# A change to a kernel

A Trainium2 kernel in Tile. Each change is traced through the code before it is run; then its result is given, and at the end why.

## The reference

~~~python
import math
import jax, jax.numpy as jnp
from jax import lax
import numpy as np
D_MODEL = 2048
BATCH = 1
SEQ = 256
DEPTH = 1
D_RNN = 2048
RNN_BLOCKS = 16
RNN_BLOCK_W = D_RNN // RNN_BLOCKS
CONV_W = 4
LRU_C = 8.0
HEAD_DIM = 128
HEADS_PER_GROUP = 8
DILATED_GROUPS = ((128, 1), (512, 4), (2048, 16))
N_GROUPS = len(DILATED_GROUPS)
N_ATTN_HEADS = N_GROUPS * HEADS_PER_GROUP
D_QKV = N_ATTN_HEADS * HEAD_DIM
D_ATTN_OUT = HEADS_PER_GROUP * HEAD_DIM
ATTN_BLOCK = 128
ROPE_THETA = 500000.0
ROT_DIM = HEAD_DIM // 4
NORM_EPS = 1e-6
SPLIT_SIZES = (D_RNN, D_RNN, D_QKV, D_QKV, D_QKV, D_ATTN_OUT, D_MODEL, D_MODEL)
D_IN_TOTAL = 2 * D_RNN + 3 * D_QKV + D_ATTN_OUT + 2 * D_MODEL
kernel_name = "hybrid_rglru_dilated_attn_block"
def rms_norm(x, g):
    xf = x.astype(jnp.float32)
    y = xf * lax.rsqrt(jnp.mean(xf * xf, axis=-1, keepdims=True) + NORM_EPS)
    return (y * g.astype(jnp.float32)).astype(x.dtype)
def split_columns(p):
    offs, acc = [], 0
    for s in SPLIT_SIZES[:-1]:
        acc += s
        offs.append(acc)
    return jnp.split(p, offs, axis=-1)
def partial_rope(t, pos):
    half = ROT_DIM // 2
    inv = jnp.exp(-math.log(ROPE_THETA) * jnp.arange(half, dtype=jnp.float32) * (2.0 / ROT_DIM))
    ang = pos.astype(jnp.float32)[:, None] * inv[None, :]
    cos = jnp.cos(ang)[None, :, None, :]
    sin = jnp.sin(ang)[None, :, None, :]
    tr = t[..., :ROT_DIM].astype(jnp.float32)
    t1, t2 = tr[..., :half], tr[..., half:]
    rot = jnp.concatenate([t1 * cos - t2 * sin, t2 * cos + t1 * sin], axis=-1)
    return jnp.concatenate([rot.astype(t.dtype), t[..., ROT_DIM:]], axis=-1)
def rg_lru(u, conv_w, conv_b, w_rg, b_rg, w_ig, b_ig, lru_lambda):
    B, S, C = u.shape
    xc = lax.conv_general_dilated(
        u, conv_w[:, None, :].astype(u.dtype), window_strides=(1,), padding=[(CONV_W - 1, 0)],
        dimension_numbers=("NWC", "WIO", "NWC"), feature_group_count=C) + conv_b
    xb = xc.reshape(B, S, RNN_BLOCKS, RNN_BLOCK_W)
    r = jax.nn.sigmoid(jnp.einsum('bsnc,ncd->bsnd', xb, w_rg).reshape(B, S, C) + b_rg)
    i = jax.nn.sigmoid(jnp.einsum('bsnc,ncd->bsnd', xb, w_ig).reshape(B, S, C) + b_ig)
    log_a = -LRU_C * r.astype(jnp.float32) * jax.nn.softplus(-lru_lambda.astype(jnp.float32))
    a = jnp.exp(log_a)
    b = jnp.sqrt(-jnp.expm1(2.0 * log_a)) * (i * xc).astype(jnp.float32)
    def combine(left, right):
        a1, b1 = left
        a2, b2 = right
        return a1 * a2, a2 * b1 + b2
    _, h = lax.associative_scan(combine, (a, b), axis=1)
    return h.astype(u.dtype)
def dilated_group_attention(q, k, v, window, dilation):
    B, S, H, D = q.shape
    L = S // dilation
    steps = window // dilation
    n_blk = -(-L // ATTN_BLOCK)
    Lp = n_blk * ATTN_BLOCK
    def to_blocks(t):
        t = t.reshape(B, L, dilation, H, D).transpose(0, 2, 1, 3, 4)
        t = jnp.pad(t, ((0, 0), (0, 0), (0, Lp - L), (0, 0), (0, 0)))
        return t.reshape(B, dilation, n_blk, ATTN_BLOCK, H, D)
    def with_prev(t):
        prev = jnp.pad(t, ((0, 0), (0, 0), (1, 0), (0, 0), (0, 0), (0, 0)))[:, :, :-1]
        return jnp.concatenate([prev, t], axis=3)
    qb = to_blocks(q).astype(jnp.float32)
    kk = with_prev(to_blocks(k)).astype(jnp.float32)
    vv = with_prev(to_blocks(v)).astype(jnp.float32)
    s = jnp.einsum('brnqhd,brnkhd->brnhqk', qb, kk) * (D ** -0.5)
    qi = jnp.arange(ATTN_BLOCK)[:, None]
    kj = jnp.arange(2 * ATTN_BLOCK)[None, :]
    dist = qi + ATTN_BLOCK - kj
    key_pos = jnp.arange(n_blk)[:, None, None] * ATTN_BLOCK + kj[None] - ATTN_BLOCK
    valid = (dist >= 0)[None] & (dist <= steps)[None] & (key_pos >= 0)
    s = jnp.where(valid[None, None, :, None], s, -1e30)
    m = jnp.max(s, axis=-1)
    p = jnp.exp(s - m[..., None])
    l = jnp.sum(p, axis=-1)
    o = jnp.einsum('brnhqk,brnkhd->brnqhd', p, vv) / jnp.swapaxes(l, -1, -2)[..., None]
    log_den = jnp.swapaxes(m + jnp.log(l), -1, -2)
    def from_blocks(t):
        rest = t.shape[4:]
        t = t.reshape((B, dilation, Lp) + rest)[:, :, :L]
        t = jnp.moveaxis(t, 1, 2)
        return t.reshape((B, S) + rest)
    return from_blocks(o), from_blocks(log_den)
def setup_inputs(seed: int = 0) -> dict:
    key = jax.random.key(seed)
    ks = jax.random.split(key, 16)
    f32 = jnp.float32
    nrm = lambda k, shape, scale: jax.random.normal(k, shape, f32) * scale
    u = jax.random.uniform(ks[8], (DEPTH, D_RNN), f32, 0.9, 0.999)
    s = u ** (1.0 / LRU_C)
    lru_lambda = jnp.log(s) - jnp.log1p(-s)
    return {
        "x": jax.random.normal(ks[0], (BATCH, SEQ, D_MODEL), f32),
        "ln_pre_g": 1.0 + nrm(ks[1], (DEPTH, D_MODEL), 0.02),
        "w_in": nrm(ks[2], (DEPTH, D_MODEL, D_IN_TOTAL), D_MODEL ** -0.5),
        "conv_w": nrm(ks[3], (DEPTH, CONV_W, D_RNN), CONV_W ** -0.5),
        "conv_b": nrm(ks[4], (DEPTH, D_RNN), 0.02),
        "w_rg": nrm(ks[5], (DEPTH, RNN_BLOCKS, RNN_BLOCK_W, RNN_BLOCK_W), RNN_BLOCK_W ** -0.5),
        "b_rg": nrm(ks[6], (DEPTH, D_RNN), 0.02),
        "w_ig": nrm(ks[7], (DEPTH, RNN_BLOCKS, RNN_BLOCK_W, RNN_BLOCK_W), RNN_BLOCK_W ** -0.5),
        "b_ig": nrm(ks[9], (DEPTH, D_RNN), 0.02),
        "lru_lambda": lru_lambda,
        "w_rnn_out": nrm(ks[10], (DEPTH, D_RNN, D_MODEL), D_RNN ** -0.5),
        "w_attn_out": nrm(ks[11], (DEPTH, D_ATTN_OUT, D_MODEL), D_ATTN_OUT ** -0.5),
        "w_o": nrm(ks[12], (DEPTH, D_MODEL, D_MODEL), D_MODEL ** -0.5),
        "ln_post_g": 1.0 + nrm(ks[13], (DEPTH, D_MODEL), 0.02),
    }
def reference(x, ln_pre_g, w_in, conv_w, conv_b, w_rg, b_rg, w_ig, b_ig, lru_lambda,
              w_rnn_out, w_attn_out, w_o, ln_post_g):
    B, S, _ = x.shape
    pos = jnp.arange(S)
    for layer in range(DEPTH):
        h = rms_norm(x, ln_pre_g[layer])
        proj = jnp.einsum('bsd,de->bse', h, w_in[layer])
        rnn_x, rnn_gate, q, k, v, attn_gate, g_rnn, g_attn = split_columns(proj)
        hr = rg_lru(rnn_x, conv_w[layer], conv_b[layer], w_rg[layer], b_rg[layer],
                    w_ig[layer], b_ig[layer], lru_lambda[layer])
        y_rnn = jnp.einsum('bsc,cd->bsd', hr * jax.nn.silu(rnn_gate), w_rnn_out[layer])
        q = partial_rope(q.reshape(B, S, N_ATTN_HEADS, HEAD_DIM), pos)
        k = partial_rope(k.reshape(B, S, N_ATTN_HEADS, HEAD_DIM), pos)
        v = v.reshape(B, S, N_ATTN_HEADS, HEAD_DIM)
        q = q.reshape(B, S, N_GROUPS, HEADS_PER_GROUP, HEAD_DIM)
        k = k.reshape(B, S, N_GROUPS, HEADS_PER_GROUP, HEAD_DIM)
        v = v.reshape(B, S, N_GROUPS, HEADS_PER_GROUP, HEAD_DIM)
        outs, dens = [], []
        for g, (window, dilation) in enumerate(DILATED_GROUPS):
            o_g, d_g = dilated_group_attention(q[:, :, g], k[:, :, g], v[:, :, g], window, dilation)
            outs.append(o_g)
            dens.append(d_g)
        alpha = jax.nn.softmax(jnp.stack(dens, axis=0), axis=0)
        o = jnp.sum(alpha[..., None] * jnp.stack(outs, axis=0), axis=0)
        o = o.reshape(B, S, D_ATTN_OUT).astype(x.dtype)
        y_attn = jnp.einsum('bsc,cd->bsd', o * jax.nn.silu(attn_gate), w_attn_out[layer])
        merged = jax.nn.sigmoid(g_rnn) * y_rnn + jax.nn.sigmoid(g_attn) * y_attn
        y = jnp.einsum('bsd,de->bse', merged, w_o[layer])
        x = x + rms_norm(y, ln_post_g[layer])
    return x
_drawn_inputs = setup_inputs
def setup_inputs(seed=0):
    import zlib
    import numpy as np
    out = dict(_drawn_inputs(seed))
    spreads = {}
    factors = {'b_rg': 8.0, 'b_ig': 8.0, 'ln_post_g': 3.925}
    for name, (base, spread) in spreads.items():
        noise = np.random.default_rng([zlib.crc32(name.encode()), seed]).standard_normal(out[name].shape)
        drawn = base * np.exp(spread * noise) if base else spread * noise
        out[name] = __import__('jax').numpy.asarray(drawn.astype(out[name].dtype))
    for name, factor in factors.items():
        out[name] = (out[name] * factor).astype(out[name].dtype)
    return out
~~~

## The kernel

This version passes the check below.

~~~python
import math
from contextlib import ExitStack
import concourse.bass as bass
import concourse.tile as tile
from concourse import mybir
from concourse._compat import with_exitstack
F32 = mybir.dt.float32
F32R = mybir.dt.float32r
AF = mybir.ActivationFunctionType
ALU = mybir.AluOpType
AX = mybir.AxisListType
P = 128
D = 2048
S = 256
NK = D // P
GRP = 512
HD = 128
NH = 8
NG = 3
ROT = 32
EPS = 1e-6
SCALE = HD ** -0.5
OFF_RX = 0
OFF_RG = 2048
OFF_Q = 4096
OFF_K = OFF_Q + 3072
OFF_V = OFF_K + 3072
OFF_AG = OFF_V + 3072
OFF_GR = OFF_AG + 1024
OFF_GA = OFF_GR + 2048
CW, CB, BR, BI, LAM, GP = 0, 4, 5, 6, 7, 8
NPAR = 9
WARM = 15
AHEAD = 3
@with_exitstack
def hybrid_block(ctx: ExitStack, tc: tile.TileContext, x, xt, par, g_post, w_in, w_rg, w_ig,
                 w_rnn_out, w_attn_out, w_o, masks, trig, out):
    nc = tc.nc
    ctx.enter_context(tc.manual_schedule(engines={mybir.EngineType.SP, mybir.EngineType.PE, mybir.EngineType.Activation, mybir.EngineType.DVE,
                                          mybir.EngineType.Pool}))
    const = ctx.enter_context(tc.tile_pool(name="const", bufs=1))
    big = ctx.enter_context(tc.tile_pool(name="big", bufs=1))
    raw = ctx.enter_context(tc.tile_pool(name="raw", bufs=3))
    spl = ctx.enter_context(tc.tile_pool(name="spl", bufs=4))
    work = ctx.enter_context(tc.tile_pool(name="work", bufs=2))
    ps_acc = ctx.enter_context(tc.tile_pool(name="ps_acc", bufs=2, space=bass.MemoryType.PSUM))
    ps_aux = ctx.enter_context(tc.tile_pool(name="ps_aux", bufs=4, space=bass.MemoryType.PSUM))
    NBIG = 28
    def bigt(name, dt=F32):
        return big.tile([P, 1024], dt, name=name, tag="big", bufs=NBIG)
    def split(src, name, eng=None):
        h, l = bigt(f"{name}h", F32R), bigt(f"{name}l", F32R)
        nc.scalar.activation(h, src, AF.Copy)
        (eng or nc.vector).tensor_tensor(l, src, h.bitcast(F32), op=ALU.subtract)
        return h, l
    def turn(dst, srcs, name):
        tr = work.tile([P, 2, 4, P], F32, name=f"tr{name}", tag="turn")
        for t in range(2):
            nc.vector.transpose(tr[:, t].rearrange("p e n -> p (e n)"), srcs[t])
        d4 = dst.rearrange("p (t b n) -> p t b n", t=2, b=4)
        for b in range(4):
            yield 1.0
            for e in range(4):
                nc.sync.dma_start(d4[e * 32:(e + 1) * 32, :, b, :], tr[b * 32:(b + 1) * 32, :, e, :])
    def split_turned(t, name):
        h, l = bigt(f"{name}h", F32R), bigt(f"{name}l", F32R)
        src, h4, l4 = (a.rearrange(f"p ({o}) -> p u c i", u=8, c=4, i=32)
                       for a, o in ((t, "u c i"), (h, "c u i"), (l, "c u i")))
        nc.scalar.activation(h4, src, AF.Copy)
        nc.vector.tensor_tensor(l4, src, h4.bitcast(F32), op=ALU.subtract)
        return h, l
    jobs = []
    now = [0]
    def tick():
        now[0] += 1
        heavy = True
        for job in list(jobs):
            if job[0] <= now[0] and (heavy or job[2]):
                heavy = heavy and job[2]
                step(job)
    def step(job):
        try:
            d = next(job[1])
            job[2] = isinstance(d, float)
            job[0] = now[0] + int(d)
        except StopIteration:
            jobs.remove(job)
    def spawn(gen):
        job = [now[0], gen, False]
        jobs.append(job)
        step(job)
    def finish_jobs():
        while jobs:
            tick()
    ones = const.tile([P, P], F32, name="ones")
    nc.gpsimd.memset(ones, 1.0)
    warm = ps_aux.tile([P, GRP], F32, name="warm", tag="aux")
    for _ in range(WARM):
        nc.tensor.matmul(warm[:, 0:P], ones, ones, start=True, stop=True)
    par_sb = const.tile([P, NPAR, NK], F32, name="par_sb")
    xh, xl = [], []
    sq = [bigt("sq0"), bigt("sq1")]
    nc.sync.dma_start(par_sb, par)
    def load_x(q, n):
        t, h, l = bigt(f"xr{q}"), bigt(f"xh{q}", F32R), bigt(f"xl{q}", F32R)
        for k0 in range(0, 4, n):
            r0 = q * 512 + k0 * P
            nc.sync.dma_start(t[:, k0 * S:(k0 + n) * S].rearrange("p (k n) -> p k n", n=S),
                              xt[r0:r0 + n * P, :].rearrange("(k p) n -> p k n", p=P))
            yield
        for k in range(4):
            s = slice(k * S, (k + 1) * S)
            gk = par_sb[:, GP, q * 4 + k:q * 4 + k + 1]
            nc.scalar.activation(h[:, s], t[:, s], AF.Copy, scale=gk)
            nc.vector.scalar_tensor_tensor(l[:, s], t[:, s], gk, h[:, s].bitcast(F32), op0=ALU.mult, op1=ALU.subtract)
            xh.append(h[:, s])
            xl.append(l[:, s])
            if k == 3:
                nc.gpsimd.tensor_tensor(sq[min(q, 1)], t, t, op=ALU.mult)
                if q:
                    nc.gpsimd.tensor_tensor(sq[0], sq[0], sq[1], op=ALU.add)
            if (k + 1) % n == 0 or n == 4:
                yield
    plan = []
    for half in range(2):
        for g in range(NG):
            c0 = g * 1024 + half * GRP
            plan += [(w_in, OFF_Q + c0, NK, f"q{g}{half}"), (w_in, OFF_K + c0, NK, f"k{g}{half}")]
        plan += [(w_in, OFF_V + g * 1024 + half * GRP, NK, f"v{g}{half}") for g in range(NG)]
        plan.append((w_in, OFF_AG + half * GRP, NK, f"ag{half}"))
    plan += [(w_in, OFF_GA + j * GRP, NK, f"ga{j}") for j in range(4)]
    for j in range(4):
        plan += [(w_in, OFF_RX + j * GRP, NK, f"rx{j}"), (w_in, OFF_RG + j * GRP, NK, f"rg{j}")]
        if j < 2:
            plan += [(w_attn_out, jj * GRP, 8, f"ao{jj}") for jj in (2 * j, 2 * j + 1)]
        elif j == 2:
            plan.append((w_in, OFF_GR, NK, "gr0"))
    plan += [(w_in, OFF_GR + j * GRP, NK, f"gr{j}") for j in range(1, 4)]
    plan += [(w_rnn_out, j * GRP, NK, f"ro{j}") for j in range(4)]
    plan += [(w_o, j * GRP, range(3), f"o{j}") for j in range(2)] + [(w_o, j * GRP, [3], f"o{j}") for j in range(2)]
    plan += [(w_o, j * GRP, NK, f"o{j}") for j in range(2, 4)]
    def raw_stream():
        first = True
        for w, col0, nk, tag in plan:
            for kq in range(nk // 4) if isinstance(nk, int) else nk:
                t = raw.tile([P, 4, GRP], F32, name=f"raw_{tag}_{kq}", tag="raw")
                n = 4 if not first else 1 if kq == 0 else 2
                xs = load_x(kq, n) if first else iter(())
                for k0 in range(0, 4, n):
                    next(xs, None)
                    r0 = (kq * 4 + k0) * P
                    nc.sync.dma_start(t[:, k0:k0 + n, :], w[r0:r0 + n * P, col0:col0 + GRP]
                                      .rearrange("(k p) n -> p k n", p=P))
                yield tag, kq * 4, n, t, xs
            first = False
    def weight_stream():
        raws, queue = raw_stream(), []
        while True:
            while len(queue) < 3:
                r = next(raws, None)
                if r is None:
                    break
                queue.append(r)
            if not queue:
                return
            tag, kk0, n, t, xs = queue[0]
            for k in range(0, 4, 2):
                h = spl.tile([P, 2, GRP], F32R, name=f"wh_{tag}_{kk0 + k}", tag="wh")
                l = spl.tile([P, 2, GRP], F32R, name=f"wl_{tag}_{kk0 + k}", tag="wl")
                m = min(n, 2)
                for i in range(0, 2, m):
                    next(xs, None)
                    src = t[:, k + i:k + i + m, :]
                    nc.scalar.activation(h[:, i:i + m, :], src, AF.Copy)
                    nc.vector.tensor_tensor(l[:, i:i + m, :], src, h[:, i:i + m, :].bitcast(F32), op=ALU.subtract)
                if k == 2:
                    queue.pop(0)
                    for r in raws:
                        queue.append(r)
                        break
                yield tag, kk0 + k, [(h[:, kk, :], l[:, kk, :]) for kk in range(2)]
    stream = weight_stream()
    ready = []
    def next_pair(tag):
        while len(ready) <= AHEAD:
            p = next(stream, None)
            if p is None:
                break
            ready.append(p)
        p = ready.pop(0)
        assert p[0] == tag
        return p[1], p[2]
    def mm_tok(acc, t, k, lh, ll, wh, wl, nk):
        ts = slice(t * P, (t + 1) * P)
        acc = acc[t] if isinstance(acc, list) else acc[:, t, :]
        nc.tensor.matmul(acc, lh[k][:, ts], wh, start=(k == 0), stop=False)
        nc.tensor.matmul(acc, lh[k][:, ts], wl, start=False, stop=False)
        nc.tensor.matmul(acc, ll[k][:, ts], wh, start=False, stop=(k == nk - 1))
    def proj_tok(lh, ll, nk, tag, acc=None, steps=None):
        if acc is None:
            acc = ps_acc.tile([P, 2, GRP], F32, name=f"acc_{tag}", tag="acc")
        for _ in range(steps or nk // 2):
            k0, pair = next_pair(tag)
            for kk, (wh, wl) in enumerate(pair):
                for t in range(2):
                    mm_tok(acc, t, k0 + kk, lh, ll, wh, wl, nk)
            tick()
        return acc
    def proj_chan(tag):
        acc = ps_acc.tile([P, 4, S], F32, name=f"acc_{tag}", tag="acc")
        for _ in range(NK // 2):
            k0, pair = next_pair(tag)
            for kk, (wh, wl) in enumerate(pair):
                k = k0 + kk
                for c in range(4):
                    cs = slice(c * P, (c + 1) * P)
                    nc.tensor.matmul(acc[:, c, :], wh[:, cs], xh[k], start=(k == 0 and c % 2 == 0),
                                     stop=False, skip_group_check=True)
                    nc.tensor.matmul(acc[:, c, :], wh[:, cs], xl[k], start=False, stop=False,
                                     skip_group_check=True)
                    nc.tensor.matmul(acc[:, c, :], wl[:, cs], xh[k], start=False, stop=(k == NK - 1),
                                     skip_group_check=True)
            tick()
        return acc
    mask_sb = const.tile([P, 2, GRP], F32, name="mask_sb")
    trig_sb = const.tile([P, 2, 2, ROT], F32, name="trig_sb")
    rstd = const.tile([P, 2], F32, name="rstd")
    rstd_bc = const.tile([P, S], F32, name="rstd_bc")
    def norm_stats(kind, acc):
        s = sq[0]
        nc.gpsimd.tensor_tensor(s[:, 0:512], s[:, 0:512], s[:, 512:1024], op=ALU.add)
        nc.gpsimd.tensor_tensor(s[:, 0:256], s[:, 0:256], s[:, 256:512], op=ALU.add)
        yield 5
        pb = ps_aux.tile([P, 512], F32, name="pb", tag="aux")
        nc.tensor.matmul(pb[:, 0:S], ones, s[:, 0:S], start=True, stop=True)
        for t in range(2):
            nc.tensor.matmul(pb[:, S + t:S + t + 1], s[:, t * P:(t + 1) * P], ones[:, 0:1], start=False, stop=True,
                             skip_group_check=True)
        for dst, src in ((rstd_bc, pb[:, 0:S]), (rstd, pb[:, S:S + 2])):
            nc.vector.tensor_scalar(dst, src, 1.0 / D, EPS, op0=ALU.mult, op1=ALU.add)
        for dst in (rstd_bc, rstd):
            nc.scalar.activation(dst, dst, AF.Sqrt)
            nc.vector.reciprocal(dst, dst)
        yield 1
        yield from qk_group(kind, 0, 0, acc)
    sp = const.tile([P, 4, NK], F32, name="sp")
    def softplus():
        lam = par_sb[:, LAM, :]
        e, z, z2, acc = (sp[:, i, :] for i in range(4))
        yield 3
        nc.vector.tensor_scalar(z, lam, -1.0, None, op0=ALU.mult)
        nc.vector.tensor_tensor(z, z, lam, op=ALU.max)
        nc.scalar.activation(e, z, AF.Exp, scale=-1.0)
        yield 1
        nc.vector.tensor_scalar(z, e, 2.0, None, op0=ALU.add)
        nc.vector.reciprocal(z, z)
        nc.vector.tensor_tensor(z, z, e, op=ALU.mult)
        nc.vector.tensor_tensor(z2, z, z, op=ALU.mult)
        nc.vector.tensor_scalar(acc, z2, 1.0 / 19, 1.0 / 17, op0=ALU.mult, op1=ALU.add)
        for n in (15, 13, 11, 9, 7, 5, 3, 1):
            nc.vector.tensor_tensor(acc, acc, z2, op=ALU.mult)
            nc.vector.tensor_scalar(acc, acc, 1.0 / n, None, op0=ALU.add)
            if n % 4 == 3:
                yield 2
        nc.vector.tensor_tensor(acc, acc, z, op=ALU.mult)
        nc.vector.tensor_scalar(e, lam, -1.0, 0.0, op0=ALU.mult, op1=ALU.max)
        nc.vector.scalar_tensor_tensor(e, acc, 2.0, e, op0=ALU.mult, op1=ALU.add)
        nc.vector.tensor_scalar(e, e, -8.0, None, op0=ALU.mult)
    def natural(ap):
        return ap.rearrange("p (l q r) -> p r q l", l=16, q=4, r=4)
    def classes(ap):
        return ap.rearrange("p (r q l) -> p r q l", l=16, q=4, r=4)
    hsv = {}
    def load_gates(j):
        gw = bigt(f"gw{j}")
        for i, w in enumerate((w_rg, w_ig)):
            nc.sync.dma_start(gw[:, i * 512:(i + 1) * 512].rearrange("p (n d) -> p n d", d=P),
                              w[j * 4:j * 4 + 4].rearrange("n c d -> c n d"))
        return gw
    def rnn_front(j, acc, gw, nsp):
        u, xc = bigt(f"u{j}"), bigt(f"xc{j}")
        for c in range(4):
            cs = slice(c * S, (c + 1) * S)
            nc.vector.tensor_tensor(natural(u[:, cs]), classes(acc[:, c, :]), classes(rstd_bc), op=ALU.mult)
        gwh, gwl = split(gw, f"gw{j}", nc.gpsimd)
        for c in range(4):
            yield 1
            n, c0 = j * 4 + c, c * S
            def pp(i):
                return par_sb[:, i, n:n + 1]
            nc.gpsimd.tensor_scalar(xc[:, c0:c0 + S], u[:, c0:c0 + S], pp(CW + 3), pp(CB), op0=ALU.mult, op1=ALU.add)
            for back in (1, 2, 3):
                nc.vector.scalar_tensor_tensor(xc[:, c0 + back:c0 + S], u[:, c0:c0 + S - back], pp(CW + 3 - back),
                                               xc[:, c0 + back:c0 + S], op0=ALU.mult, op1=ALU.add)
        yield 1
        xch, xcl = split(xc, f"xc{j}")
        yield 2
        rt, it = bigt(f"rt{j}"), bigt(f"it{j}")
        for c in range(4):
            if c:
                yield 1
            n = j * 4 + c
            cs = slice(c * S, (c + 1) * S)
            pg = ps_aux.tile([P, 2, S], F32, name=f"pg{n}", tag="aux")
            for i in range(2):
                ws = slice((i * 4 + c) * P, (i * 4 + c + 1) * P)
                nc.tensor.matmul(pg[:, i, :], gwh[:, ws], xch[:, cs], start=(i == 0), stop=False, skip_group_check=True)
                nc.tensor.matmul(pg[:, i, :], gwh[:, ws], xcl[:, cs], start=False, stop=False, skip_group_check=True)
                nc.tensor.matmul(pg[:, i, :], gwl[:, ws], xch[:, cs], start=False, stop=True, skip_group_check=True)
            nc.scalar.activation(rt[:, cs], pg[:, 0, :], AF.Sigmoid, bias=par_sb[:, BR, n:n + 1])
            nc.scalar.activation(it[:, cs], pg[:, 1, :], AF.Sigmoid, bias=par_sb[:, BI, n:n + 1])
        nc.gpsimd.tensor_tensor(it, it, xc, op=ALU.mult)
        yield 1
        a, th = bigt(f"a{j}"), bigt(f"th{j}")
        for c in range(4):
            if c == 2:
                yield 2
            n = j * 4 + c
            cs = slice(c * S, (c + 1) * S)
            nc.scalar.activation(a[:, cs], rt[:, cs], AF.Exp, scale=nsp[:, n:n + 1])
            nc.scalar.activation(th[:, cs], rt[:, cs], AF.Tanh, scale=nsp[:, n:n + 1])
        nc.gpsimd.tensor_tensor(rt, a, a, op=ALU.mult)
        yield 2
        nc.vector.scalar_tensor_tensor(th, rt, 1.0, th, op0=ALU.add, op1=ALU.mult)
        yield 1
        nc.scalar.activation(th, th, AF.Sqrt, scale=-1.0)
        yield 2
        nc.vector.tensor_tensor(it, it, th, op=ALU.mult)
        yield 1
        h = bigt(f"h{j}")
        hsv[j] = h
        for c in range(4):
            cs = slice(c * S, (c + 1) * S)
            nc.vector.tensor_tensor_scan(h[:, cs], a[:, cs], it[:, cs], 0.0, ALU.mult, ALU.add)
    rnn_h, rnn_l = {}, {}
    def rnn_back(j, acc):
        z = bigt(f"z{j}")
        z4 = z.rearrange("p (c n) -> p c n", n=S)
        nc.vector.tensor_tensor(z4, acc, rstd_bc.unsqueeze(1).to_broadcast([P, 4, S]), op=ALU.mult)
        sg = bigt(f"sg{j}")
        nc.scalar.activation(sg, z, AF.Sigmoid)
        nc.gpsimd.tensor_tensor(z, z, sg, op=ALU.mult)
        yield 2
        while j not in hsv:
            yield 1
        yield 1
        for c in range(4):
            cs = slice(c * S, (c + 1) * S)
            nc.vector.tensor_tensor(classes(z[:, cs]), classes(z[:, cs]), natural(hsv[j][:, cs]), op=ALU.mult)
        yield 1
        h, l = split(z, f"rn{j}", nc.gpsimd)
        for c in range(4):
            rnn_h[j * 4 + c] = h[:, c * S:(c + 1) * S]
            rnn_l[j * 4 + c] = l[:, c * S:(c + 1) * S]
    qkv = {}
    def qk_group(kind, g, half, acc):
        tr = bigt(f"{kind}T{g}{half}")
        hf = ROT // 2
        rs = []
        for t in range(2):
            if t:
                yield 1
            r = work.tile([P, 4, 4, 32], F32, name=f"{kind}r{g}{half}{t}", tag="rope")
            nc.scalar.activation(r.rearrange("p e h j -> p h e j"), acc[:, t, :].rearrange("p (h e j) -> p h e j", h=4, e=4),
                                 AF.Copy, scale=rstd[:, t:t + 1])
            m = work.tile([P, 2, 4, ROT], F32, name=f"{kind}m{g}{half}{t}", tag="ropem")
            rot = r[:, 0]
            cosb = trig_sb[:, t, 0, :].unsqueeze(1).to_broadcast([P, 4, ROT])
            nc.vector.tensor_tensor(m[:, 0], rot, cosb, op=ALU.mult)
            for o in range(2):
                sn = trig_sb[:, t, 1, o * hf:(o + 1) * hf].unsqueeze(1).to_broadcast([P, 4, hf])
                nc.vector.tensor_tensor(m[:, 1, :, o * hf:(o + 1) * hf], rot[:, :, (1 - o) * hf:(2 - o) * hf], sn,
                                        op=ALU.mult)
            nc.vector.tensor_tensor(rot, m[:, 0], m[:, 1], op=ALU.add)
            rs.append(r.rearrange("p e h j -> p (e h j)"))
        yield from turn(tr, rs, f"{kind}{g}{half}")
        yield 3
        if g == 0:
            qkv[kind, g, half] = tuple(a.rearrange("p (c n) -> p c n", c=4) for a in split_turned(tr, f"{kind}s{half}"))
        elif kind == "q":
            q = bigt(f"qc{g}{half}")
            nc.gpsimd.tensor_copy(q.rearrange("p (h u i) -> p u h i", h=4, u=8), tr.rearrange("p (u h i) -> p u h i", u=8, h=4))
            qkv[kind, g, half] = q.rearrange("p (h n) -> p h n", h=4)
        else:
            qkv[kind, g, half] = tr.rearrange("p (t b h i) -> p t b h i", t=2, b=4, h=4)
    def v_group(g, half, acc):
        v = bigt(f"v{g}{half}")
        v4 = v.rearrange("p (t h d) -> p t h d", t=2, d=HD)
        for t in range(2):
            nc.scalar.activation(v4[:, t].rearrange("p h d -> p (h d)"), acc[:, t, :], AF.Copy,
                                 scale=rstd[:, t:t + 1])
        qkv["v", g, half] = v4
    sgate = {}
    def attn_gate(half, acc):
        z = bigt(f"agz{half}")
        sg = bigt(f"ags{half}")
        z3, s3 = (a.rearrange("p (t n) -> p t n", n=GRP) for a in (z, sg))
        for t in range(2):
            nc.scalar.activation(z3[:, t], acc[:, t, :], AF.Copy, scale=rstd[:, t:t + 1])
            nc.scalar.activation(s3[:, t], acc[:, t, :], AF.Sigmoid, scale=rstd[:, t:t + 1])
        nc.vector.tensor_tensor(z, z, sg, op=ALU.mult)
        sgate[half] = z3
    prob, rden = {}, {}
    def scores(half, hh):
        h = half * 4 + hh
        rden[h] = const.tile([P, 2, 4], F32, name=f"rd{h}")
        (qh, ql), (kh, kl) = qkv["q", 0, half], qkv["k", 0, half]
        exs = []
        for t in range(2):
            if t:
                yield 1
            ts = slice(t * P, (t + 1) * P)
            st = rden[h][:, t]
            ss = ps_aux.tile([P, GRP], F32, name=f"ss{h}{t}", tag="aux")
            nc.tensor.matmul(ss[:, :S], qh[:, hh, ts], kh[:, hh, :], start=True, stop=False)
            nc.tensor.matmul(ss[:, :S], qh[:, hh, ts], kl[:, hh, :], start=False, stop=False)
            nc.tensor.matmul(ss[:, :S], ql[:, hh, ts], kh[:, hh, :], start=False, stop=True)
            for g in (1, 2):
                nc.tensor.matmul(ss[:, (g + 1) * P:(g + 2) * P], qkv["q", g, half][:, hh, ts],
                                 qkv["k", g, half][:, t, :, hh, :], start=True, stop=True)
            sm = work.tile([P, GRP], F32, name=f"sm{h}{t}", tag="sm")
            nc.vector.tensor_tensor_reduce(out=sm, in0=ss, in1=mask_sb[:, t], scale=1.0, scalar=-3e38, op0=ALU.add,
                                           op1=ALU.max, accum_out=st[:, 0:1])
            nc.vector.tensor_scalar(st[:, 1:2], st[:, 0:1], -SCALE, None, op0=ALU.mult)
            ex = work.tile([P, GRP], F32, name=f"ex{h}{t}", tag="ex")
            nc.scalar.activation(ex.rearrange("p (e c j) -> p c e j", e=4, c=4),
                                 sm.rearrange("p (c e j) -> p c e j", c=4, e=4),
                                 AF.Exp, bias=st[:, 1:2], scale=SCALE, accum_out=st[:, 2:3])
            exs.append(ex)
        yield 1
        nc.vector.reciprocal(rden[h][:, :, 3:4], rden[h][:, :, 2:3])
        pt = bigt(f"pt{h}")
        yield from turn(pt, exs, f"p{h}")
        yield 3
        prob[h] = bigt(f"pr{h}").rearrange("p (t c n) -> p t c n", t=2, c=4)
        for t in range(2):
            nc.gpsimd.tensor_copy(prob[h][:, t].rearrange("p c (b i) -> p b c i", b=4),
                                  pt[:, t * GRP:(t + 1) * GRP].rearrange("p (b c i) -> p b c i", b=4, c=4))
    aoh, aol = {}, {}
    og = {}
    def weighted(half, hh):
        h = half * 4 + hh
        if hh == 0:
            og[half] = [work.tile([P, 4, 4, 32], F32, name=f"og{half}{t}", tag="og") for t in range(2)]
        oo = ps_aux.tile([P, GRP], F32, name=f"oo{h}", tag="aux")
        for t in range(2):
            ts = slice(t * P, (t + 1) * P)
            for c, (g, kt) in enumerate(((0, 0), (0, 1), (1, t), (2, t))):
                nc.tensor.matmul(oo[:, ts], prob[h][:, t, c, :], qkv["v", g, half][:, kt, hh, :],
                                 start=(c == 0 and t == 0), stop=(c == 3), skip_group_check=True)
        for t in range(2):
            ts = slice(t * P, (t + 1) * P)
            nc.vector.scalar_tensor_tensor(og[half][t][:, :, hh, :], oo[:, ts].rearrange("p (e j) -> p e j", e=4),
                                           rden[h][:, t, 3:4],
                                           sgate[half][:, t, hh * HD:(hh + 1) * HD].rearrange("p (e j) -> p e j", e=4),
                                           op0=ALU.mult, op1=ALU.mult)
        if hh == 3:
            yield 1
            ot = bigt(f"ot{half}")
            yield from turn(ot, [o.rearrange("p e h j -> p (e h j)") for o in og[half]], f"o{half}")
            yield 3
            h, l = split_turned(ot, f"at{half}")
            for c in range(4):
                aoh[half * 4 + c], aol[half * 4 + c] = (a[:, c * S:(c + 1) * S] for a in (h, l))
    def after(n, gen):
        yield n
        yield from gen
    for half in range(2):
        for g in range(NG):
            if half == 0 and g == 0:
                spawn(norm_stats("q", proj_tok(xh, xl, NK, "q00")))
                nc.sync.dma_start(trig_sb, trig)
                nc.sync.dma_start(mask_sb, masks)
                spawn(qk_group("k", g, half, proj_tok(xh, xl, NK, "k00")))
            else:
                spawn(qk_group("q", g, half, proj_tok(xh, xl, NK, f"q{g}{half}")))
                spawn(qk_group("k", g, half, proj_tok(xh, xl, NK, f"k{g}{half}")))
        for hh in range(4):
            spawn(after(9, scores(half, hh)))
        for g in range(NG):
            v_group(g, half, proj_tok(xh, xl, NK, f"v{g}{half}"))
        attn_gate(half, proj_tok(xh, xl, NK, f"ag{half}"))
        for hh in range(4):
            spawn(after(2, weighted(half, hh)))
    def gate(j, nm):
        acc = proj_tok(xh, xl, NK, f"{nm}{j}")
        s = bigt(f"{nm}{j}").rearrange("p (t n) -> p t n", n=GRP)
        for t in range(2):
            nc.scalar.activation(s[:, t], acc[:, t, :], AF.Sigmoid, scale=rstd[:, t:t + 1])
        return s
    nsp = sp[:, 0, :]
    spawn(after(2, softplus()))
    ya = [gate(j, "ga") for j in range(4)]
    finish_jobs()
    def y_attn(j):
        acc = proj_tok(aoh, aol, 8, f"ao{j}")
        for t in range(2):
            nc.vector.tensor_tensor(ya[j][:, t], acc[:, t, :], ya[j][:, t], op=ALU.mult)
    gr = []
    for j in range(4):
        gw = load_gates(j)
        spawn(rnn_front(j, proj_chan(f"rx{j}"), gw, nsp))
        spawn(rnn_back(j, proj_chan(f"rg{j}")))
        if j < 2:
            y_attn(2 * j)
            y_attn(2 * j + 1)
        elif j == 2:
            gr.append(gate(0, "gr"))
    for j in range(1, 4):
        gr.append(gate(j, "gr"))
    finish_jobs()
    mh, ml = {}, {}
    def merge(j, acc):
        m3, mt, ms = gr[j], bigt(f"mt{j}"), []
        for t in range(2):
            if t:
                yield 1
            nc.vector.tensor_tensor(m3[:, t], acc[:, t, :], m3[:, t], op=ALU.mult)
            m = work.tile([P, GRP], F32, name=f"m{j}{t}", tag="ex")
            nc.vector.tensor_tensor(m.rearrange("p (e c j) -> p c e j", e=4, c=4), *(
                a[:, t].rearrange("p (c e j) -> p c e j", c=4, e=4) for a in (m3, ya[j])), op=ALU.add)
            ms.append(m)
        yield from turn(mt, ms, f"m{j}")
        yield 3
        h, l = split_turned(mt, f"m{j}")
        for c in range(4):
            mh[j * 4 + c], ml[j * 4 + c] = (a[:, c * S:(c + 1) * S] for a in (h, l))
    gp = [bigt(f"gp{i}") for i in range(2)]
    xres = [[bigt(f"xres{t}{i}") for i in range(2)] for t in range(2)]
    def load_last():
        for i in range(2):
            nc.sync.dma_start(gp[i], g_post[i * 1024:(i + 1) * 1024].partition_broadcast(P))
            yield 5
        for t in range(2):
            for i in range(2):
                nc.sync.dma_start(xres[t][i], x[t * P:(t + 1) * P, i * 1024:(i + 1) * 1024])
                yield 4
    for j in range(4):
        spawn(merge(j, proj_tok(rnn_h, rnn_l, NK, f"ro{j}")))
    spawn(after(2, load_last()))
    y = [[bigt(f"y{t}{i}") for i in range(2)] for t in range(2)]
    fin = const.tile([P, 2, 8], F32, name="fin")
    eps = const.tile([P, 1], F32, name="eps")
    nc.gpsimd.memset(eps, EPS)
    def square(j, t, acc):
        s2 = work.tile([P, GRP], F32, name=f"sq{j}{t}", tag="sm")
        nc.scalar.activation(s2, acc, AF.Square, accum_out=fin[:, t, j:j + 1])
    def gain(j, t, acc):
        cs = slice((j % 2) * GRP, (j % 2 + 1) * GRP)
        nc.vector.tensor_tensor(y[t][j // 2][:, cs], acc, gp[j // 2][:, cs], op=ALU.mult)
    def last(t, acc):
        f = fin[:, t]
        square(3, t, acc)
        nc.vector.tensor_scalar(f[:, 5:6], f[:, 3:4], f[:, 4:5], 1.0 / D, op0=ALU.add, op1=ALU.mult)
        nc.scalar.activation(f[:, 6:7], f[:, 5:6], AF.Sqrt, bias=eps)
        gain(3, t, acc)
        nc.vector.reciprocal(f[:, 7:8], f[:, 6:7])
        for j in (1, 0, 2, 3):
            cs = slice((j % 2) * GRP, (j % 2 + 1) * GRP)
            yj, xj = y[t][j // 2][:, cs], xres[t][j // 2][:, cs]
            if j == 0:
                nc.scalar.activation(yj, yj, AF.Copy, scale=f[:, 7:8])
                nc.gpsimd.tensor_tensor(yj, yj, xj, op=ALU.add)
            else:
                nc.vector.scalar_tensor_tensor(yj, yj, f[:, 7:8], xj, op0=ALU.mult, op1=ALU.add)
        for j in (1, 2, 0, 3):
            cs = slice((j % 2) * GRP, (j % 2 + 1) * GRP)
            nc.sync.dma_start(out[t * P:(t + 1) * P, j * GRP:(j + 1) * GRP], y[t][j // 2][:, cs])
    accs = [proj_tok(mh, ml, NK, f"o{j}", steps=6) for j in range(2)]
    for j in range(3):
        acc = proj_tok(mh, ml, NK, f"o{j}", *((accs[j], 2) if j < 2 else ()))
        for t in range(2):
            square(j, t, acc[:, t, :])
            gain(j, t, acc[:, t, :])
    finish_jobs()
    for t in range(2):
        nc.vector.tensor_reduce(fin[:, t, 4:5], fin[:, t, 0:3], axis=AX.X, op=ALU.add)
    acc = [ps_aux.tile([P, GRP], F32, name=f"acc_o3{t}", tag="aux") for t in range(2)]
    held = []
    for i in range(NK // 2):
        k0, pair = next_pair("o3")
        if i < NK // 4:
            for kk, (wh, wl) in enumerate(pair):
                for t in range(2):
                    mm_tok(acc, t, k0 + kk, mh, ml, wh, wl, NK)
        else:
            held.append((k0, pair))
    for t in range(2):
        for k0, pair in held:
            for kk, (wh, wl) in enumerate(pair):
                mm_tok(acc, t, k0 + kk, mh, ml, wh, wl, NK)
        last(t, acc[t])
_INS = ["x", "xt", "par", "g_post", "w_in", "w_rg", "w_ig", "w_rnn_out", "w_attn_out", "w_o", "masks", "trig"]
def _constants():
    import numpy as np
    n = np.arange(S)
    tok = (n // 64) + 4 * ((n % 64) // 16) + 16 * (n % 16)
    masks = np.full((2, P, GRP), -1e30, np.float32)
    for t in range(2):
        q = tok[t * P:(t + 1) * P][:, None]
        own = tok[t * P:(t + 1) * P][None, :]
        d0 = q - tok[None, :]
        d1 = q - own
        masks[t, :, :S][(d0 >= 0) & (d0 <= 128)] = 0.0
        masks[t, :, S:S + P][(d1 >= 0) & (d1 % 4 == 0) & (d1 <= 512)] = 0.0
        masks[t, :, S + P:][(d1 >= 0) & (d1 % 16 == 0) & (d1 <= 2048)] = 0.0
    half = ROT // 2
    inv = np.exp(np.float32(-math.log(500000.0)) * np.arange(half, dtype=np.float32) * np.float32(2.0 / ROT))
    ang = tok.astype(np.float32)[:, None] * inv[None, :].astype(np.float32)
    cos, sin = np.cos(ang), np.sin(ang)
    trig = np.stack([np.concatenate([cos, cos], 1), np.concatenate([-sin, sin], 1)], 1).astype(np.float32)
    trig = trig.reshape(2, P, 2, ROT).transpose(1, 0, 2, 3)
    return np.ascontiguousarray(masks.transpose(1, 0, 2)), np.ascontiguousarray(trig)
def kernel(x, ln_pre_g, w_in, conv_w, conv_b, w_rg, b_rg, w_ig, b_ig, lru_lambda,
           w_rnn_out, w_attn_out, w_o, ln_post_g):
    import numpy as np
    import concourse.bacc as bacc
    from concourse.bass_utils import run_bass_kernel_spmd as run
    x = np.asarray(x)
    xp = np.ascontiguousarray(x[0].reshape(16, 4, 4, D).transpose(2, 1, 0, 3).reshape(S, D))
    rows = [np.asarray(conv_w)[0], np.asarray(conv_b), np.asarray(b_rg), np.asarray(b_ig),
            np.asarray(lru_lambda), np.asarray(ln_pre_g)]
    par = np.concatenate(rows, 0).reshape(NPAR, NK, P).transpose(2, 0, 1)
    masks, trig = _constants()
    given = {
        "x": xp, "xt": xp.T, "par": par, "g_post": np.asarray(ln_post_g)[0], "w_in": np.asarray(w_in)[0],
        "w_rg": np.asarray(w_rg)[0], "w_ig": np.asarray(w_ig)[0], "w_rnn_out": np.asarray(w_rnn_out)[0],
        "w_attn_out": np.asarray(w_attn_out)[0], "w_o": np.asarray(w_o)[0], "masks": masks, "trig": trig,
    }
    nc = bacc.Bacc("TRN2", target_bir_lowering=False, num_devices=1)
    arrays, args = {}, []
    for name in _INS:
        a = np.ascontiguousarray(given[name])
        arrays[f"in_{name}_dram"] = a
        args.append(nc.dram_tensor(f"in_{name}_dram", a.shape, mybir.dt.from_np(a.dtype), kind="ExternalInput").ap())
    args.append(nc.dram_tensor("out_0_dram", (S, D), F32, kind="ExternalOutput").ap())
    with tile.TileContext(nc, schedule_with_timeline_sim=True) as tc:
        hybrid_block(tc, *args)
    r = run(nc, [arrays], core_ids=[0])
    got = r.results[0]["out_0_dram"]
    return np.ascontiguousarray(got.reshape(4, 4, 16, D).transpose(2, 1, 0, 3)).reshape(1, S, D)
~~~

## The check

Each version is built for the chip and then run in the instruction-level simulator with its race detector on. The run must end, and the outputs must be finite and agree with the reference within bounds. A version can fail by a data race, a semaphore race, a deadlock, NaN or inf, wrong values, a read of memory that it has not written, or a refusal by the build. The simulator fills memory that was never written with NaN and refuses most reads of bytes that still belong to an earlier tile. Tile gives a tile its slot at its first write; tiles of one tag take their slots in the order in which the code first writes them, while other ready work may be reordered; a deadlock over slots is found when the kernel is built. The race detector takes semaphore waits and drains, with what follows from them, as order. Queue order serves between TensorE's matmuls and transposes, except in the row-tile case below; on another engine it does not order a compute instruction's write after an earlier compute instruction's read, whatever the distance. It also counts as data races, when nothing orders them, two engines on one PSUM bank and 32-partition quadrant, reads included; two matmuls from different row tiles of one tiling mode into one bank and quadrant; and two Pool instructions in which different Q7 cores both read or both write the same 16 partitions, the cores being counted from each operand's start partition. A wait on an engine's compute instruction covers its earlier compute instructions. Most reads of SBUF or PSUM bytes last written under another tensor's name are refused, padding included.

## Change 1, to the kernel above

~~~diff
--- before.py
+++ after.py
@@ -30,7 +30,7 @@
 OFF_GA = OFF_GR + 2048
 CW, CB, BR, BI, LAM, GP = 0, 4, 5, 6, 7, 8
 NPAR = 9
-WARM = 15
+WARM = 11
 AHEAD = 3
 @with_exitstack
 def hybrid_block(ctx: ExitStack, tc: tile.TileContext, x, xt, par, g_post, w_in, w_rg, w_ig,
@@ -94,15 +94,18 @@
             tick()
     ones = const.tile([P, P], F32, name="ones")
     nc.gpsimd.memset(ones, 1.0)
+    first = const.tile([P, 1], F32, name="first")
+    nc.scalar.activation(first, ones[:, 0:1], AF.Copy)
     warm = ps_aux.tile([P, GRP], F32, name="warm", tag="aux")
     for _ in range(WARM):
         nc.tensor.matmul(warm[:, 0:P], ones, ones, start=True, stop=True)
     par_sb = const.tile([P, NPAR, NK], F32, name="par_sb")
     xh, xl = [], []
     sq = [bigt("sq0"), bigt("sq1")]
-    nc.sync.dma_start(par_sb, par)
     def load_x(q, n):
         t, h, l = bigt(f"xr{q}"), bigt(f"xh{q}", F32R), bigt(f"xl{q}", F32R)
+        if q == 0:
+            nc.sync.dma_start(par_sb, par)
         for k0 in range(0, 4, n):
             r0 = q * 512 + k0 * P
             nc.sync.dma_start(t[:, k0 * S:(k0 + n) * S].rearrange("p (k n) -> p k n", n=S),
@@ -147,10 +150,13 @@
                 n = 4 if not first else 1 if kq == 0 else 2
                 xs = load_x(kq, n) if first else iter(())
                 for k0 in range(0, 4, n):
-                    next(xs, None)
+                    if n > 1:
+                        next(xs, None)
                     r0 = (kq * 4 + k0) * P
                     nc.sync.dma_start(t[:, k0:k0 + n, :], w[r0:r0 + n * P, col0:col0 + GRP]
                                       .rearrange("(k p) n -> p k n", p=P))
+                    if n == 1:
+                        next(xs)
                 yield tag, kq * 4, n, t, xs
             first = False
     def weight_stream():
@@ -169,10 +175,13 @@
                 l = spl.tile([P, 2, GRP], F32R, name=f"wl_{tag}_{kk0 + k}", tag="wl")
                 m = min(n, 2)
                 for i in range(0, 2, m):
-                    next(xs, None)
+                    if m == 2:
+                        next(xs, None)
                     src = t[:, k + i:k + i + m, :]
                     nc.scalar.activation(h[:, i:i + m, :], src, AF.Copy)
                     nc.vector.tensor_tensor(l[:, i:i + m, :], src, h[:, i:i + m, :].bitcast(F32), op=ALU.subtract)
+                    if m == 1:
+                        next(xs)
                 if k == 2:
                     queue.pop(0)
                     for r in raws:
@@ -374,7 +383,7 @@
             nc.vector.tensor_tensor(rot, m[:, 0], m[:, 1], op=ALU.add)
             rs.append(r.rearrange("p e h j -> p (e h j)"))
         yield from turn(tr, rs, f"{kind}{g}{half}")
-        yield 3
+        yield 5
         if g == 0:
             qkv[kind, g, half] = tuple(a.rearrange("p (c n) -> p c n", c=4) for a in split_turned(tr, f"{kind}s{half}"))
         elif kind == "q":
@@ -403,6 +412,8 @@
     prob, rden = {}, {}
     def scores(half, hh):
         h = half * 4 + hh
+        while ("k", 2, half) not in qkv or ("q", 2, half) not in qkv:
+            yield 1
         rden[h] = const.tile([P, 2, 4], F32, name=f"rd{h}")
         (qh, ql), (kh, kl) = qkv["q", 0, half], qkv["k", 0, half]
         exs = []
@@ -476,7 +487,7 @@
                 spawn(qk_group("q", g, half, proj_tok(xh, xl, NK, f"q{g}{half}")))
                 spawn(qk_group("k", g, half, proj_tok(xh, xl, NK, f"k{g}{half}")))
         for hh in range(4):
-            spawn(after(9, scores(half, hh)))
+            spawn(after(3, scores(half, hh)))
         for g in range(NG):
             v_group(g, half, proj_tok(xh, xl, NK, f"v{g}{half}"))
         attn_gate(half, proj_tok(xh, xl, NK, f"ag{half}"))
@@ -540,8 +551,6 @@
     spawn(after(2, load_last()))
     y = [[bigt(f"y{t}{i}") for i in range(2)] for t in range(2)]
     fin = const.tile([P, 2, 8], F32, name="fin")
-    eps = const.tile([P, 1], F32, name="eps")
-    nc.gpsimd.memset(eps, EPS)
     def square(j, t, acc):
         s2 = work.tile([P, GRP], F32, name=f"sq{j}{t}", tag="sm")
         nc.scalar.activation(s2, acc, AF.Square, accum_out=fin[:, t, j:j + 1])
@@ -551,21 +560,22 @@
     def last(t, acc):
         f = fin[:, t]
         square(3, t, acc)
-        nc.vector.tensor_scalar(f[:, 5:6], f[:, 3:4], f[:, 4:5], 1.0 / D, op0=ALU.add, op1=ALU.mult)
-        nc.scalar.activation(f[:, 6:7], f[:, 5:6], AF.Sqrt, bias=eps)
-        gain(3, t, acc)
-        nc.vector.reciprocal(f[:, 7:8], f[:, 6:7])
-        for j in (1, 0, 2, 3):
-            cs = slice((j % 2) * GRP, (j % 2 + 1) * GRP)
+        nc.scalar.activation(f[:, 5:6], f[:, 3:4], AF.Sqrt, bias=f[:, 4:5], scale=1.0 / D)
+        nc.vector.reciprocal(f[:, 6:7], f[:, 5:6])
+        hw = GRP // 2
+        for j, c0, c1 in ((1, 0, hw), (1, hw, GRP), (0, 0, GRP), (2, 0, GRP), (3, 0, GRP)):
+            if j == 3:
+                gain(3, t, acc)
+            cs = slice((j % 2) * GRP + c0, (j % 2) * GRP + c1)
             yj, xj = y[t][j // 2][:, cs], xres[t][j // 2][:, cs]
             if j == 0:
-                nc.scalar.activation(yj, yj, AF.Copy, scale=f[:, 7:8])
+                nc.scalar.activation(yj, yj, AF.Copy, scale=f[:, 6:7])
                 nc.gpsimd.tensor_tensor(yj, yj, xj, op=ALU.add)
             else:
-                nc.vector.scalar_tensor_tensor(yj, yj, f[:, 7:8], xj, op0=ALU.mult, op1=ALU.add)
-        for j in (1, 2, 0, 3):
-            cs = slice((j % 2) * GRP, (j % 2 + 1) * GRP)
-            nc.sync.dma_start(out[t * P:(t + 1) * P, j * GRP:(j + 1) * GRP], y[t][j // 2][:, cs])
+                nc.vector.scalar_tensor_tensor(yj, yj, f[:, 6:7], xj, op0=ALU.mult, op1=ALU.add)
+        for j, c0, c1 in ((1, 0, hw), (1, hw, GRP), (2, 0, GRP), (0, 0, GRP), (3, 0, GRP)):
+            cs = slice((j % 2) * GRP + c0, (j % 2) * GRP + c1)
+            nc.sync.dma_start(out[t * P:(t + 1) * P, j * GRP + c0:j * GRP + c1], y[t][j // 2][:, cs])
     accs = [proj_tok(mh, ml, NK, f"o{j}", steps=6) for j in range(2)]
     for j in range(3):
         acc = proj_tok(mh, ml, NK, f"o{j}", *((accs[j], 2) if j < 2 else ()))
@@ -575,6 +585,7 @@
     finish_jobs()
     for t in range(2):
         nc.vector.tensor_reduce(fin[:, t, 4:5], fin[:, t, 0:3], axis=AX.X, op=ALU.add)
+        nc.vector.tensor_scalar(fin[:, t, 4:5], fin[:, t, 4:5], 1.0 / D, EPS, op0=ALU.mult, op1=ALU.add)
     acc = [ps_aux.tile([P, GRP], F32, name=f"acc_o3{t}", tag="aux") for t in range(2)]
     held = []
     for i in range(NK // 2):
~~~

### Trace

1. Hunks in order.
 - `WARM` goes 15→11.
 - New const tile `first` [128,1], written by ScalarE from `ones`.
 - The `par_sb` DMA moves inside `load_x` for q = 0.
 - `raw_stream` issues each weight DMA before its `next(xs)` when n = 1.
 - `weight_stream` splits weights before x when m = 1.
 - `qk_group` waits 5 ticks instead of 3 after its turn.
 - `scores` polls `qkv`; its delay goes 9→3.
 - `eps` is removed; `last` uses columns 4, 5, 6 of `fin`, moves `gain(3)`, and splits chunk j = 1 into 256-column halves.
 - Column 4 of `fin` gets an in-place `tensor_scalar`.

2. Warm-up. `first` is written from `ones[:, 0:1]`, which the GpSimd memset wrote under that name; Tile adds the wait. Nothing reads `first`. The variable `first` in `raw_stream` is local to that function. `warm` is never read and column 0:128 stays in its bank, so 11 matmuls change no value.

3. Generator counts: can a bare `next(xs)` run out and raise?
 - For kq = 0, n = 1, `load_x` yields four times in its DMA loop and four times in the split loop, since `(k + 1) % 1 == 0`.
 - `raw_stream` calls it for k0 = 0, 1, 2, 3: four DMAs.
 - `weight_stream` calls it for (k,i) = (0,0), (0,1), (2,0), (2,1): splits 0 to 3. The eighth call ends at the yield after the `sq` multiply. No StopIteration arises.
 - For kq = 1..3, n = 2: two DMA calls, then two calls with m = 2 that each split two k. Unchanged.
 - Later groups have n = 4, m = 2 and an empty iterator with a default.

4. Is `xh[k]` appended before a matmul uses it? A pair is yielded only after both i trips, each now ending in `next(xs)`, so `xh[0]`, `xh[1]` exist before pair 0 leaves. The q = 3 part is split by the eighth pair, as before.

5. `par_sb` is now first written at the first `next(xs)`, after weight DMA k0 = 0. Its first reader is `gk` in the split loop, which starts on the fifth call. The write precedes it in code, so Tile sees a read after a write. The ScalarE weight split ahead of it needs only the raw tile. SP has no wait on either at that point.

6. Tick schedule, half 0. Tick 8 ends q00; `norm_stats` resumes at 13, `qk_group` at 14, second trip at 15, DMAs at 16–19, done at 19 + 5 = 24. k00 starts at 16, turns at 17, done at 26. Both `turn` slots are used (15–19, 17–21), never three. Accumulator q00 is read by 15, before q10 reuses its slot after 16.

7. Scores. Let T = 48 be the end of k20. q20 finishes at T+2; k20 turns at T+1, DMAs T+2..T+5, done at T+10. Scores jobs are due at T+3; job hh 0 polls with `yield 1`, an int, so it takes the heavy turn. Could that starve k20? `jobs` is walked in list order and k20 stands earlier; its DMA steps are floats besides. At T+10 the key appears. Groups 0 and 1 were set many ticks before, so the untested keys exist.

8. Does `prob[h]` exist when `weighted` reads it? hh 0: T+11, T+12, turn T+13, DMAs T+14..17, done T+20. hh 1: T+14, 15, turn 16, done T+23. hh 2: T+17, 18, turn 19, done T+26. T+20 goes to hh 0's finish, so hh 3 runs T+21, T+22; T+23 goes to hh 1's finish; turn T+24, DMAs to T+28, done T+31. `weighted` is spawned at T+32 and due at T+34. The margin is three ticks; no KeyError. Half 1 has T = 128 and the same arithmetic, as half 0's jobs end near 93.

9. Work slots. `turn` intervals are 13–17, 16–20, 19–23, 24–28: at most two live. `ex` pairs are read by transposes at each turn start before the next head's first write. At the halves' boundary, the `weighted` turn (86–90) and the q01 turn (89–93) make two. `rope` pairs are consumed at their turn start. No third tile of a two-slot tag needs a slot whose last reader comes later.

10. The `big` tag, 28 slots. Around T+20: x splits 8, q/k 8, v 2, one finished `pr`, `pt` for hh 0 just ending and two more, giving about 22. After T+22 the eight q/k tiles are free; by T+32 there are 8 + 3 + 4 plus two gate tiles. Half 1 adds two `at` tiles, later `ga` tiles up to four. All are below 28, so the later finish makes no slot cycle.

11. Weight slots. `next_pair` keeps four pairs live against four `spl` slots, and the order swap inside a pair changes neither count nor first-write order of `wh`/`wl`. PSUM `aux` tiles remain short-lived, in order.

12. Final norm. `fin[:, t, 4:5]` becomes sum/D + EPS after the reduce; the operands are [128,1] and the in-place dependence is tracked by Tile. Then `AF.Sqrt` with `bias=f[:, 4:5], scale=1.0 / D` gives sqrt(f3/D + sum/D + EPS). The Trainium skill's ScalarE page states out = func(scale·in + bias), with a [128,1] pointer bias allowed. Column 3 is written by `square(3)` beforehand. Column 6 is the reciprocal; column 7 has no remaining use. `eps` had no other reader.

13. Chunks. j = 1 covers columns 512:768 and 768:1024 of `y[t][0]`; out columns 512:768 and 768:1024 match. `gain(3)` writes 512:1024 of `y[t][1]` before j = 3 is read; j = 2 reads 0:512, written by `gain(2)`. Each output column is stored once, after its update.

14. PSUM in `last`: does VectorE's `gain(3)` meet ScalarE's `square(3)` on one bank? VectorE's reciprocal ahead of it waits on Sqrt, which follows square on ScalarE, and Tile serialises same-bank accesses of two engines. Matmuls for t = 1 go to another `aux` bank.

15. No fault was found. The riskiest access is `prob[h]` for the last head in `weighted`, closed by `spawn(after(2, weighted(half, hh)))` at T+34 against T+31. SBUF growth is nil: one small tile in, one out. The forecast is a pass, with the remaining doubt on slot timing.

Verdict before the run: it passes the check (chance of passing: 88 in 100).

### Result

The version passed the check.

## Why change 1 passed

A near version gave wrong values:

~~~text
output 0 (1, 256, 2048): relative error 9.445e-01 (under 2e-2 is asked for); farthest at (0, 235, 563): -0.5559081435203552 for -19.182113647460938
~~~

From that version to this one:

~~~diff
--- before.py
+++ after.py
@@ -31,5 +31,5 @@
 CW, CB, BR, BI, LAM, GP = 0, 4, 5, 6, 7, 8
 NPAR = 9
-WARM = 12
+WARM = 11
 AHEAD = 3
 @with_exitstack
@@ -586,4 +586,5 @@
     for t in range(2):
         nc.vector.tensor_reduce(fin[:, t, 4:5], fin[:, t, 0:3], axis=AX.X, op=ALU.add)
+        nc.vector.tensor_scalar(fin[:, t, 4:5], fin[:, t, 4:5], 1.0 / D, EPS, op0=ALU.mult, op1=ALU.add)
     acc = [ps_aux.tile([P, GRP], F32, name=f"acc_o3{t}", tag="aux") for t in range(2)]
     held = []
~~~

The fault most easily made lies in the final norm. `eps` and the separate mean are gone, so `nc.scalar.activation(f[:, 5:6], f[:, 3:4], AF.Sqrt, bias=f[:, 4:5], scale=1.0 / D)` must receive a bias already in mean units. The Trainium skill's ScalarE page gives func(scale·in + bias): the scale does not reach the bias. `nc.vector.tensor_scalar(fin[:, t, 4:5], fin[:, t, 4:5], 1.0 / D, EPS, op0=ALU.mult, op1=ALU.add)` supplies both the division and EPS, giving sqrt(total/D + EPS).

The near version lacks that line. With four roughly equal column groups, its root is sqrt(total/(4D) + 3·total/4), about 39 times too large, so the normalised term nearly vanishes and the output is close to `x`. With `ln_post_g` about 3.925, that predicts a relative error near 0.969 · (1 − 1/39), about 0.944; the message says 9.445e-01. Its farthest element, -0.556 for -19.18, fits a lost term of about -19.1. The other differing line, `WARM`, changes only matmuls into `warm`, which nothing reads. The values are finite and each access ordered, so only the comparison shows the fault.

On a chip. No chip run of this version is shown, and a pass in the simulator leaves that open.

The trace in hindsight. The forecast was right. Step 12 decides it: column 4 "becomes sum/D + EPS after the reduce", and the root follows from that. The near run confirms that this line carries the result. Step 15 instead calls `prob[h]` the riskiest access; its count holds on recounting: the last head finishes at T+31 and `weighted` is due at T+34. The eight calls of `next(xs)` for n = 1 and the 22 `big` tiles around T+20 also recount correctly. The pass settles the doubt over slot timing left in step 15.

To carry over. When a mean and epsilon are folded into an activation's scale and bias, check that the bias operand is already scaled and holds epsilon, because the scale multiplies only the input.
